# A change to a kernel

A Trainium2 kernel in Tile. Each change is traced through the code before it is run; then its result is given, and at the end why.

## The inputs

From the reference program:

~~~python
D_MODEL = 1024
BATCH = 1
SEQ = 512
DEPTH = 1
SSM_GROUP = 16
SSM_WIDTH = D_MODEL // 2
SSM_GROUPS = SSM_WIDTH // SSM_GROUP
SSM_STATE = 64
CONV_WIDTH = D_MODEL
CONV_K = 3
D_FF = 4 * D_MODEL
NORM_EPS = 1e-6
DT_MIN = 1e-3
DT_MAX = 1e-1
SPLIT_SIZES = (SSM_WIDTH, CONV_WIDTH, CONV_WIDTH, CONV_WIDTH, D_MODEL, D_MODEL)
IN_COLS = sum(SPLIT_SIZES)
SPLIT_POINTS = tuple(int(v) for v in np.cumsum(SPLIT_SIZES)[:-1])
CTX_LEN = 256
GRID_W = 64
MIX_W = D_MODEL
F_W = MIX_W // 2
F_GROUPS = 4
F_GROUP_W = F_W // F_GROUPS
DN_W = MIX_W - F_W
DN_HEADS = 4
DK = DN_W // DN_HEADS
DV = DN_W // DN_HEADS
QK_W = DN_HEADS * DK
V_W = DN_HEADS * DV
CONV_CH = 2 * QK_W + V_W
W_IN = F_W + CONV_CH + V_W + 4 * DN_HEADS
CHUNK = 64
N_GROUPS = 4
EXPERTS_PER_GROUP = 8
N_EXPERTS = N_GROUPS * EXPERTS_PER_GROUP
TOP_K = 2
D_EXPERT = D_MODEL // 2
MOE_BLOCK = 128
EPS = 1e-6
_drawn_inputs = setup_inputs
def setup_inputs(seed=0):
    out = dict(first_inputs(seed))
    for name, value in second_inputs(seed + 1).items():
        if name != "x":
            out[name + "_2"] = value
    return out
def setup_inputs(seed=0):
    import zlib
    import numpy as np
    out = dict(_drawn_inputs(seed))
    spreads = {}
    factors = {'lam_re': 64.0,
     'lam_im': 30.208,
     'log_dt': 28.752,
     'ssm_b_re': 39.779,
     'ssm_b_im': 31.544,
     'ssm_c_re': 38.712,
     'ssm_c_im': 40.552,
     'conv_b': 4.546,
     'norm_mlp_g': 2.725,
     'ctx_2': 5.347,
     'c_ctx_2': 8.0,
     'b_mod_2': 4.131,
     'norm1_g_2': 7.313,
     'onorm_g_2': 8.0,
     'norm2_g_2': 4.418,
     'b_group_2': 8.0,
     'b_router_2': 25.938,
     'final_g_2': 8.456}
    for name, (base, spread) in spreads.items():
        noise = np.random.default_rng([zlib.crc32(name.encode()), seed]).standard_normal(out[name].shape)
        drawn = base * np.exp(spread * noise) if base else spread * noise
        out[name] = __import__('jax').numpy.asarray(drawn.astype(out[name].dtype))
    for name, factor in factors.items():
        out[name] = (out[name] * factor).astype(out[name].dtype)
    return out
~~~

## The kernel

This version passes the check below. Parts that the changes do not touch are left out, as marked.

~~~python
import math
import numpy as np
from contextlib import ExitStack
import concourse.bass as bass
from concourse import mybir
F32 = mybir.dt.float32
F32R = mybir.dt.float32r
I32 = mybir.dt.int32
AF = mybir.ActivationFunctionType
ALU = mybir.AluOpType
PSUM = bass.MemoryType.PSUM
P = 128
D = 1024
T = 512
# ... lines 15 to 21 stand in the diff
    f32 = np.float32
    p = np.arange(P)
    q = p % 64
    j64 = np.arange(64)
    j32 = np.arange(32)
    parts = {}
    parts["ident"] = np.eye(P)
    same = (p[:, None] // 64) == (p[None, :] // 64)
    parts["triF"] = same & (p[:, None] <= p[None, :])
    parts["triB"] = same & (p[:, None] >= p[None, :])
    parts["same"] = same
    parts["triS"] = p[:, None] < p[None, :]
    parts["mS0"] = j64[None, :] < q[:, None]
    parts["mS1"] = j64[None, :] > q[:, None]
    parts["mI0"] = j64[None, :] >= q[:, None]
    parts["mI1"] = j64[None, :] <= q[:, None]
    r = p % 32
    parts["i32"] = j32[None, :] == r[:, None]
    for s in (1, 2, 4, 8, 16):
        up = ((r[:, None] // (2 * s)) == (j32[None, :] // (2 * s))) \
            & ((r[:, None] // s) % 2 == 0) & ((j32[None, :] // s) % 2 == 1)
        lo = ((r[:, None] // (2 * s)) == (j32[None, :] // (2 * s))) \
            & ((r[:, None] // s) % 2 == 1) & ((j32[None, :] // s) % 2 == 0)
        if s == 1:
            parts["l1_0"], parts["l1_1"] = -1.0 * lo, -1.0 * up
        else:
# ... lines 48 to 54 stand in the diff
        cols += v.shape[1]
    out["c_pack"] = np.concatenate([v.astype(f32) for v in parts.values()], 1)
    sel = np.zeros((8, 8, P), f32)
    for i in range(8):
        sel[i, i] = 1.0
    out["c_sel"] = sel.reshape(8, 8 * P)
    def cs(num, den):
        a = 2 * np.pi * ((num % den).astype(np.float64)) / den
        return np.cos(a).astype(f32), np.sin(a).astype(f32)
    c, s = cs(p[:, None] * p[None, :], P)
    out["c_dft1"] = np.concatenate([c, s], 1)
    t = np.arange(256)
    d2 = np.zeros((P, 2, 2, 2, 256), f32)
    for par in range(2):
        c, s = cs(t[:, None] * (2 * t[None, :] + par), T)
# ... lines 70 to 75 left out
class Kern:
    def __init__(self, tc, es, ins):
        self.tc, self.nc, self.es, self.ins = tc, tc.nc, es, ins
        self.n = 0
        self.fillers = []
    def nm(self, s):
        self.n += 1
        return f"{s}_{self.n}"
    def pool(self, name, bufs=1, space=None, es=None, **kw):
        es = es or self.es
        if space is None:
            return es.enter_context(self.tc.tile_pool(name=name, bufs=bufs, **kw))
        return es.enter_context(self.tc.tile_pool(name=name, bufs=bufs, space=space, **kw))
# ... lines 89 to 99 left out
    def weights(self, w, r0, kt, c0, cols):
        nc = self.nc
        W = self.wp.tile([P, 8, 256], F32, tag="w", bufs=2, name=self.nm("w"))
        nc.sync.dma_start(
            W[:, :kt, :cols], w[r0:r0 + kt * P, c0:c0 + cols].rearrange("(k p) c -> p k c", p=P))
        for c in range(0, cols, P):
            H = self.wp.tile([P, 8, P], F32R, tag="wh", bufs=2, name=self.nm("wh"))
            L = self.wp.tile([P, 8, P], F32R, tag="wl", bufs=2, name=self.nm("wl"))
            nc.scalar.copy(H[:, :kt], W[:, :kt, c:c + P])
            self.lsub.tensor_sub(L[:, :kt], W[:, :kt, c:c + P], f(H[:, :kt]))
            yield H, L
    def acc3(self, ps, H, L, aH, aL, kt, sl=slice(None)):
        nc = self.nc
        for k in range(kt):
            nc.tensor.matmul(ps, H[:, k], aH[:, k, sl], start=(k == 0), stop=False)
            nc.tensor.matmul(ps, H[:, k], aL[:, k, sl], start=False, stop=False)
        for k in range(kt):
            nc.tensor.matmul(ps, L[:, k], aH[:, k, sl], start=False, stop=(k == kt - 1))
    def dense(self, w, aH, aL, consume, c0, ncols, r0=0, kt=8, fill=0):
        m = 0
        for c in range(c0, c0 + ncols, 256):
            for H, L in self.weights(w, r0, kt, c, 256):
                ps = self.pp.tile([P, T], F32, tag="acc", bufs=3, name=self.nm("acc"))
# ... lines 123 to 126 left out
    def split(self, src, H, L):
        self.nc.scalar.copy(H, src)
        self.nc.vector.tensor_sub(L, src, f(H))
    def rsqrt(self, out, v, w, q, scale, eps):
        nc = self.nc
        nc.vector.tensor_scalar(w, v, scale, eps, op0=ALU.mult, op1=ALU.add)
# ... lines 133 to 137 left out
    def exp_small(self, pool, out, x, shape, tag):
        nc = self.nc
        k = pool.tile(shape, F32, tag=tag + "k", name=self.nm("ek"))
        r = pool.tile(shape, F32, tag=tag + "r", name=self.nm("er"))
        x0 = pool.tile(shape, F32, tag=tag + "x", name=self.nm("ex"))
        ki = pool.tile(shape, I32, tag=tag + "i", name=self.nm("ei"))
# ... lines 144 to 161 left out
    def setup(self):
        nc = self.nc
        ins = self.ins
        self.cp = self.pool("const")
        self.wes = ExitStack()
        self.es.enter_context(self.wes)
        self.wp = self.pool("wts", es=self.wes, side="right")
        self.pp = self.pool("ps", space=PSUM, es=self.ppes)
        self.lsub = nc.vector
        pk = self.cp.tile([P, ins["c_pack"].shape[1]], F32, name="pk")
        nc.scalar.dma_start(pk, ins["c_pack"])
        self.c = {k: pk[:, o:o + n] for k, (o, n) in COFF.items()}
        self.ident = self.c["ident"]
        self.ones = self.cp.tile([P, P], F32, name="ones")
        nc.vector.memset(self.ones, 1.0)
        tes = ExitStack()
        tp = self.pool("setup", es=tes)
        rows = [("b_in", 44), ("norm_mix_g", 8), ("conv_b", 8), ("conv_w", 24), ("norm_mlp_g", 8),
# ... lines 180 to 185 left out
        for name, n in rows:
            a = ins[name]
            while len(a.shape) > 2:
                a = a[0]
            if len(a.shape) == 2:
# ... lines 191 to 201 left out
        pt = self.pp.tile([P, T], F32, tag="tp", bufs=1, name=self.nm("tp"))
        nc.tensor.transpose(pt[:, :32], lr, self.ident[:32, :32])
        nc.vector.tensor_copy(self.lam, pt[:, :32])
# ... lines 205 to 208 left out
        for nm_, o, n in (("group", 0, 4), ("router", 4, 32)):
            nc.scalar.dma_start(self.wr[:, :, o:o + n], ins[f"w_{nm_}_2"][0].rearrange("(k p) c -> p k c", p=P))
            nc.scalar.dma_start(self.br[:, o:o + n], ins[f"b_{nm_}_2"].to_broadcast([P, n]))
    def transpose(self, out, in_, eng=None):
        nc = self.nc
        pt = self.pp.tile([P, T], F32, tag="tp", bufs=1, name=self.nm("tp"))
        nc.tensor.transpose(pt[:, :P], in_, self.ident)
        (eng or nc.vector).tensor_copy(out, pt[:, :P])
    def load_rows(self, ap, tag, pool=None):
        xt = (pool or self.ap_).tile([P, 4, D], F32, tag=tag, name=self.nm("xt"))
        for t in range(4):
            (self.nc.sync, self.nc.scalar)[t % 2].dma_start(xt[:, t], ap[t * P:(t + 1) * P, :])
        return xt
    def to_cols(self, xt, take):
        for k in range(KD):
            pt = self.pp.tile([P, T], F32, tag="acc", bufs=3, name=self.nm("acc"))
            for t in range(4):
                self.nc.tensor.transpose(pt[:, t * P:(t + 1) * P], xt[:, t, k * P:(k + 1) * P], self.ident)
            take(k, pt)
    def load_x(self, ap):
        nc = self.nc
        ss, rr, rw, rq = (self.cp.tile([P, 4], F32, name="x" + n) for n in ("ss", "rr", "rw", "rq"))
        xt = self.load_rows(ap, "D")
        for t in range(4):
            sq = self.a2.tile([P, D], F32, tag="F", name=f"sq{t}")
            nc.scalar.activation(sq, xt[:, t], AF.Square, accum_out=ss[:, t:t + 1])
        self.rsqrt(rr, ss, rw, rq, 1.0 / D, 1e-6)
        xn = self.ap_.tile([P, 4, D], F32, tag="E", name="xn")
        for t in range(4):
            nc.vector.tensor_scalar(xn[:, t], xt[:, t], rr[:, t:t + 1], None, op0=ALU.mult)
        g = self.v["norm_mix_g"]
        def take(k, pt):
            nc.scalar.activation(self.aH[:, k], pt, AF.Copy, scale=g[:, k:k + 1])
            nc.vector.scalar_tensor_tensor(
                self.aL[:, k], pt, g[:, k:k + 1], f(self.aH[:, k]), op0=ALU.mult, op1=ALU.subtract)
        self.to_cols(xn, take)
    def s5_prep(self, kp, sp):
        nc, ins = self.nc, self.ins
# ... lines 247 to 250 left out
        ldt, dt, mag, th, k, r, x2, s4, c4, tmp = (t(n) for n in
            ("ldt", "dt", "mag", "th", "kk", "rr", "x2", "s4", "c4", "tmp"))
        for g2 in range(2):
            src = ins["log_dt"][0].rearrange("(j g) -> g j", g=2)[g2:g2 + 1, :]
            nc.scalar.dma_start(ldt[64 * g2:64 * g2 + 64, :], src.to_broadcast([64, 16]))
        V = nc.vector
# ... lines 257 to 261 left out
        V.tensor_scalar(k, k, MAGIC, None, op0=ALU.subtract)
# ... lines 263 to 269 left out
        V.tensor_scalar(q, r, 0.25, None, op0=ALU.mult)
# ... lines 271 to 275 left out
        V.scalar_tensor_tensor(s4, s4, 1.0, q, op0=ALU.add, op1=ALU.mult)
# ... lines 277 to 281 left out
        V.tensor_scalar(c4, c4, 1.0, None, op0=ALU.add)
# ... lines 283 to 312 left out
        V.tensor_tensor(fa, abB, f(ph).unsqueeze(2).broadcast_to(FS), op=ALU.mult)
        V.tensor_scalar(fb, fa, MAGIC, MAGIC, op0=ALU.add, op1=ALU.subtract)
        V.tensor_sub(fa, fa, fb)
        V.tensor_tensor(fb, abB, pl.unsqueeze(2).broadcast_to(FS), op=ALU.mult)
# ... lines 317 to 353 left out
    def s5(self, sp, u, zH, zL):
        nc = self.nc
        V, G = nc.vector, nc.gpsimd
        S = [P, T]
        def t(tag, bufs=1):
            return sp.tile(S, F32, tag=tag, bufs=bufs, name=self.nm(tag))
        st = {}
        for j in range(16):
# ... lines 362 to 368 left out
            sn, cs = t("sn", 2), t("cs", 2)
# ... lines 370 to 387 left out
            zr, zi = m2, m4
# ... lines 389 to 415 left out
    def block1(self):
        nc, ins = self.nc, self.ins
        V, A = nc.vector, nc.scalar
        B = [P, KD, T]
# ... lines 420 to 428 left out
        xH, xL = self.aH, self.aL
# ... lines 430 to 444 left out
        cH = ap_.tile(B, F32R, tag="D", name="cH")
        cL = ap_.tile(B, F32R, tag="E", name="cL")
        cw, cb = self.v["conv_w"], self.v["conv_b"]
# ... lines 448 to 490 left out
            s = tp.tile([P, T], F32, tag="sg", bufs=2, name=self.nm("sg"))
# ... lines 492 to 498 left out
        mH = ap_.tile(B, F32R, tag="D", name="mH")
        mL = ap_.tile(B, F32R, tag="E", name="mL")
        def take_gs(m, ps):
            s = tp.tile([P, T], F32, tag="sg", bufs=2, name=self.nm("sg"))
# ... lines 503 to 510 left out
        self.hT = hT = hp.tile(B, F32, tag="hT", name="hT")
# ... lines 512 to 525 left out
                s = tp.tile([P, T], F32, tag="sg", bufs=2, name=self.nm("sg"))
# ... lines 527 to 533 left out
        xp = self.pool("ctxk", es=fes)
# ... lines 535 to 537 left out
            fH = ap_.tile(B, F32R, tag="D", name=self.nm("fH"))
            fL = ap_.tile(B, F32R, tag="E", name=self.nm("fL"))
            def take_f(m, ps):
                r = tp.tile([P, T], F32, tag="sg", bufs=2, name=self.nm("sg"))
# ... lines 542 to 546 left out
                ps = self.pp.tile([P, T], F32, tag="acc", bufs=3, name=self.nm("acc"))
                nc.tensor.matmul(ps, self.ones, sq, start=True, stop=True)
                w = tp.tile([P, T], F32, tag="sg", bufs=2, name=self.nm("sg"))
# ... lines 550 to 552 left out
                s = tp.tile([P, T], F32, tag="sg", bufs=2, name=self.nm("sg"))
# ... lines 554 to 560 left out
                            s = tp.tile([P, T], F32, tag="sg", bufs=2, name=self.nm("sg"))
# ... lines 562 to 570 left out
        nc, ins = self.nc, self.ins
# ... lines 572 to 600 left out
    def mod(self):
        nc, ins = self.nc, self.ins
        with ExitStack() as es:
            mp = self.pool("mod", es=es)
# ... lines 605 to 608 left out
            pt = self.pp.tile([P, T], F32, tag="tp", bufs=1, name=self.nm("tp"))
# ... lines 610 to 620 left out
            for n in range(3):
# ... lines 622 to 632 left out
                rows = mp.tile([P, 512], F32, tag="rows", bufs=1, name=self.nm("rows"))
# ... lines 634 to 637 left out
                pt = self.pp.tile([P, T], F32, tag="tp", bufs=1, name=self.nm("tp"))
# ... lines 639 to 645 left out
    def gates(self, dp, aH, aL, nt):
        nc = self.nc
        V, A = nc.vector, nc.scalar
        S = [P, nt, 8]
        ps = self.pp.tile([P, T], F32, tag="acc", bufs=3, name=self.nm("acc"))
        for t in range(nt):
            o = ps[:, 16 * t:16 * t + 16]
            sl = slice(t * P, (t + 1) * P)
# ... lines 654 to 657 left out
        pv = ps[:, :16 * nt].rearrange("p (t c) -> p t c", c=16)
        def t_(n):
            return dp.tile(S, F32, tag=n, name=self.nm(n))
# ... lines 661 to 666 left out
        A.activation(e, e, AF.Ln, bias=1.0)
        V.scalar_tensor_tensor(g, gx, 0.0, e, op0=ALU.max, op1=ALU.add)
        V.tensor_tensor(g, g, self.ea.unsqueeze(1).broadcast_to(S), op=ALU.mult)
        V.tensor_scalar(g, g, -1.0, None, op0=ALU.mult)
        return beta, g
    def delta(self, dp, nt, kT, k_tok, v_tok, beta, g, qT, Sb, fresh, E, oT):
        nc = self.nc
        V, A, M = nc.vector, nc.scalar, nc.tensor
# ... lines 675 to 679 left out
        def t_(tag, shape, dt=F32, bufs=1):
            return dp.tile(shape, dt, tag=tag, bufs=bufs, name=self.nm(tag))
        def q_(name):
            return self.pp.tile([P, T], F32, tag="q", bufs=4, name=self.nm(name))
        c = self.c
        S8 = [P, nt, 8]
        ps = q_("gc")
# ... lines 687 to 695 left out
        V.tensor_tensor(egl, gl_ps, gc, op=ALU.subtract)
# ... lines 697 to 700 left out
        pt = self.pp.tile([P, T], F32, tag="tp", bufs=1, name=self.nm("tp"))
# ... lines 702 to 709 left out
        for hd in range(8):
# ... lines 711 to 715 left out
            for par in range(2):
                sl = slice(64 * par, 64 * par + 64)
# ... lines 718 to 727 left out
        A.activation(Zf, Zf, AF.Exp, scale=-1.0)
        Zv = Z.rearrange("p (d h) t j -> p d (h t) j", d=2)
        def pairs(aT, bT, out, mask, scale):
            for b in range(banks):
                ps = q_("kk")
                for h in range(b * hpb, (b + 1) * hpb):
                    for t in range(nt):
                        for par in range(2):
                            o = ps[64 * par:64 * par + 64, ((h - b * hpb) * nt + t) * 64:][:, :64]
                            sl = slice(t * P + 64 * par, t * P + 64 * par + 64)
                            M.matmul(o, aT[:, h, sl], bT[:, h, sl], start=True, stop=True,
                                     tile_position=(0, 64 * par), skip_group_check=True)
                hs = slice(b * hpb * nt, (b + 1) * hpb * nt)
# ... lines 741 to 754 left out
        D, Dt, Pq = inv[:, 0], inv[:, 1], inv[:, 2]
        for q in range(4):
            sl = slice(32 * q, 32 * q + 32)
# ... lines 758 to 763 left out
        V.tensor_tensor(Df, Df, i32b, op=ALU.add)
        V.transpose(Dt.rearrange("p d a j -> p (d a j)"), D.rearrange("p d a j -> p (d a j)"))
        nb2 = (2 * HT * 32) // 512
        def small(lhs, rhs, name):
            res = [q_(name) for _ in range(nb2)]
            for i in range(2 * HT):
                d, a = divmod(i, HT)
                for q in range(4):
                    sl = slice(32 * q, 32 * q + 32)
# ... lines 773 to 796 left out
        for q in range(4):
            sl = slice(32 * q, 32 * q + 32)
            V.tensor_copy(U[sl, :, :, 32 * (q % 2):32 * (q % 2) + 32], Dt[sl])
        for step in range(2):
            res = [q_("cp") for _ in range(nb2)]
            for i in range(2 * HT):
                d, a = divmod(i, HT)
                for par in range(2):
# ... lines 805 to 807 left out
                    if step == 0:
                        lhs, rhs, rows = m[src, d, a, 32 * d:32 * d + 32], Dt[src, d, a], src
                    else:
                        lhs, rhs, rows = D[dst, d, a], Pq[dst, d, a], dst
                    M.matmul(res[b][dst, o:o + 32], lhs, rhs, start=True, stop=True,
                             tile_position=(rows.start, dst.start), skip_group_check=True)
            for d in range(2):
                for par in range(2):
                    dst = slice(64 * par + 32 * d, 64 * par + 32 * d + 32)
                    for b in range(nb2):
# ... lines 818 to 820 left out
                        pv = res[b].rearrange("p (a j) -> p a j", j=32)[dst, lo - b * 16:hi - b * 16]
# ... lines 822 to 836 left out
        for h in range(4):
            for par in range(2):
                sl = slice(64 * par, 64 * par + 64)
# ... lines 840 to 854 left out
        if oT is not None:
            oT = oT()
        S = None if fresh else Sb[0]
        vb = t_("m", [P, nt, 512])
        for r in range(nch):
            fc = {0: r, 1: nch - 1 - r}
            es = t_("egr", [P, 4], bufs=2)
            for d in range(2):
                t, par = divmod(fc[d], 2)
                sl = slice(64 * par, 64 * par + 64)
                V.tensor_copy(es[sl], egl[sl, t, 4 * d:4 * d + 4])
            vn = self.pp.tile([P, T], F32, tag="tp", bufs=1, name=self.nm("vn"))
            for d in range(2):
                t, par = divmod(fc[d], 2)
                sl = slice(64 * par, 64 * par + 64)
# ... lines 870 to 873 left out
            if S is not None:
                for h in range(4):
                    hv = slice(h * P, (h + 1) * P)
                    for d in range(2):
                        t, par = divmod(fc[d], 2)
                        sl = slice(64 * par, 64 * par + 64)
# ... lines 880 to 888 left out
            for d in range(2):
                t, par = divmod(fc[d], 2)
                sl = slice(64 * par, 64 * par + 64)
# ... lines 892 to 903 left out
            if qT is not None:
                for d in range(2):
                    t, par = divmod(fc[d], 2)
                    sl = slice(64 * par, 64 * par + 64)
# ... lines 908 to 919 left out
                    pv = po[:, :256].rearrange("p (h j) -> p h j", h=4)
# ... lines 921 to 930 left out
        ps = self.pp.tile([P, T], F32, tag="tp", bufs=1, name=self.nm("tp"))
        nc.tensor.matmul(ps[:, :n], self.ones, sq, start=True, stop=True)
        self.rsqrt(rs, ps[:, :n], sq, q, 1.0, 1e-6)
        nc.vector.scalar_tensor_tensor(a, a, scale, rs, op0=ALU.mult, op1=ALU.mult)
    def tok(self, src, dst, nt, h):
        nc = self.nc
        pt = self.pp.tile([P, T], F32, tag="tp", bufs=1, name=self.nm("tp"))
# ... lines 938 to 940 left out
    def ctx_path(self, xp):
        nc, ins = self.nc, self.ins
        V, A = nc.vector, nc.scalar
# ... lines 944 to 950 left out
        xp = self.pool("ctx", es=ces)
# ... lines 952 to 966 left out
        for k in range(KD):
            pt = self.pp.tile([P, T], F32, tag="tp", bufs=1, name=self.nm("tp"))
# ... lines 969 to 977 left out
        for p_ in pads:
            V.memset(p_[:, 0:1], 0.0)
            V.memset(p_[:, n + 1:], 0.0)
        for h in range(8):
# ... lines 982 to 984 left out
            ps = self.pp.tile([P, T], F32, tag="acc", bufs=3, name=self.nm("acc"))
# ... lines 986 to 999 left out
            else:
                A.activation(o, o, AF.Silu)
                self.tok(o, v_tok, nt, h - 4)
# ... lines 1003 to 1006 left out
        with ExitStack() as des:
            dp = self.pool("cdl", es=des)
            E = dp.tile([P, 8, n], F32, name="cE")
            S1 = dp.tile([P, 8, P], F32, name="cS1")
            yield from self.delta(dp, nt, kT, k_tok, v_tok, beta, g, None, (self.S0, S1), True, E, None)
    def x_path(self):
        nc, ins = self.nc, self.ins
        V, A, M = nc.vector, nc.scalar, nc.tensor
        B = [P, KD, T]
        nt = 4
        hT, hp = self.hT, self.hp
        xp = self.pool("xp", es=self.wes, side="right")
# ... lines 1019 to 1022 left out
        x2d = self.dr.tile([P, KD, T], F32, name="x2d")
        def y_():
            return xp.tile([P, T], F32, tag="y", bufs=2, name=self.nm("y"))
        def acc_():
            return self.pp.tile([P, T], F32, tag="acc", bufs=3, name=self.nm("acc"))
# ... lines 1028 to 1030 left out
        xH = xp.tile(B, F32R, tag="B", name="hxH")
        xL = xp.tile(B, F32R, tag="C", name="hxL")
        fes = ExitStack()
        fp = self.pool("fp", es=fes)
        r1, r2, rw, rq = (fp.tile([P, T], F32, name=n) for n in ("r1", "r2", "rw", "rq"))
        ps = acc_()
        M.matmul(ps, self.ones, self.sqa, start=True, stop=True)
        self.rsqrt(r1, ps, rw, rq, 1.0 / D, 1e-6)
        ps = acc_()
        M.matmul(ps, self.ones, self.sqb, start=True, stop=True)
# ... lines 1041 to 1044 left out
        for k in range(KD):
            V.scalar_tensor_tensor(hT[:, k], hT[:, k], gF[:, k:k + 1], r1, op0=ALU.mult, op1=ALU.mult)
            y = y_()
            V.tensor_mul(y, hT[:, k], r2)
            V.tensor_scalar(y, y, G[:, k:k + 1], mx[:, k:k + 1], op0=ALU.mult, op1=ALU.add)
            self.split(y, xH[:, k], xL[:, k])
        nc.scalar.dma_start(x2d, hT)
        mxF = xp.tile([P, 2, 4, T], F32R, tag="mixF", name="mixF")
# ... lines 1053 to 1063 left out
        def take_f(m, ps):
            y = y_()
            A.copy(y, ps)
# ... lines 1067 to 1074 left out
            for b in range(2):
                p1 = acc_()
                for i in range(2):
                    sl = slice((2 * b + i) * P, (2 * b + i + 1) * P)
                    o = p1[:, 256 * i:256 * i + 256]
                    M.matmul(o, eH[:, sl], c1H, start=True, stop=False)
                    M.matmul(o, eH[:, sl], c1L, start=False, stop=False)
                    M.matmul(o, eL[:, sl], c1H, start=False, stop=True)
                pv = p1.rearrange("p (a b) -> p a b", b=256)
                A.copy(FH[:, 2 * b:2 * b + 2], pv)
                V.tensor_sub(FL[:, 2 * b:2 * b + 2], pv, f(FH[:, 2 * b:2 * b + 2]))
            p2 = acc_()
            for par in range(2):
                o = p2[:, 256 * par:256 * par + 256]
                k = 0
                for tau in range(2):
                    for cs in range(2):
                        fh = FH[:, 2 * par + tau, cs * P:(cs + 1) * P]
                        fl = FL[:, 2 * par + tau, cs * P:(cs + 1) * P]
                        M.matmul(o, fh, d2H[:, tau, par, cs], start=(k == 0), stop=False)
                        M.matmul(o, fh, d2L[:, tau, par, cs], start=False, stop=False)
                        M.matmul(o, fl, d2H[:, tau, par, cs], start=False, stop=(k == 3))
                        k += 1
            pv = p2.rearrange("p (a m) -> p m a", a=2)
            hv = mF[:, m].rearrange("p (m a) -> p m a", a=2)
            lv = mFl[:, m].rearrange("p (m a) -> p m a", a=2)
            A.activation(hv, pv, AF.Copy, scale=1.0 / 256)
            V.scalar_tensor_tensor(lv, pv, 1.0 / 256, f(hv), op0=ALU.mult, op1=ALU.subtract)
        self.dense(w, xH, xL, take_f, 0, 512)
        fes.close()
        des = ExitStack()
# ... lines 1106 to 1110 left out
        E = hp.tile([P, 8, T], F32, tag="hT", name="E")
        pad = dp.tile([P, 10, 66], F32, tag="pad", name="pad")
        nc.gpsimd.memset(pad, 0.0)
        def conv(tile_i, ps, out):
            A.copy(pad[:, 1:9, 1:65], ps.rearrange("p (a b) -> p a b", b=64))
# ... lines 1116 to 1124 left out
        def take_k(m, ps):
# ... lines 1126 to 1129 left out
            self.tok(kT[:, m], k_tok, nt, m)
# ... lines 1131 to 1135 left out
        def take_v(m, ps):
# ... lines 1137 to 1139 left out
            self.tok(y, v_tok, nt, m)
        self.dense(w, xH, xL, take_k, 1024, 512)
        beta, g = self.gates(dp, xH, xL, nt)
        self.dense(w, xH, xL, take_q, 512, 512)
        self.dense(w, xH, xL, take_v, 1536, 512)
        S1 = dp.tile([P, 8, P], F32, tag="pad", name="S1")
        late = {}
        def oT_():
            late["o"] = dp.tile([P, 4, T], F32, tag="qT", name="oT")
            return late["o"]
        self.fillers.append(self.delta(dp, nt, kT, k_tok, v_tok, beta, g, qT, (self.S0, S1), False, E, oT_))
# ... lines 1151 to 1153 left out
        self.dense(w, xH, xL, take_z, 2048, 512, fill=2)
        self.drain_fillers()
        oT = late["o"]
        mxO = xp.tile([P, 2, 4, T], F32R, tag="B", name="mixO")
        mO, mOl = mxO[:, 0], mxO[:, 1]
        on = self.v["onorm_g_2"]
        for h in range(4):
            sq, rs, q = (hp.tile([P, T], F32, tag="sq" + t, name=self.nm("on" + t)) for t in "abc")
            A.activation(sq, oT[:, h], AF.Square)
            ps = acc_()
            M.matmul(ps, self.ones, sq, start=True, stop=True)
            V.tensor_mul(oT[:, h], oT[:, h], zd[:, h])
            self.rsqrt(rs, ps, sq, q, 1.0 / P, 1e-6)
            V.scalar_tensor_tensor(rs, oT[:, h], on[:, 0:1], rs, op0=ALU.mult, op1=ALU.mult)
            self.split(rs, mO[:, h], mOl[:, h])
        des.close()
        h3 = hp.tile(B, F32, tag="hT", name="h3")
# ... lines 1171 to 1189 left out
        ps = acc_()
        M.matmul(ps, self.ones, sq, start=True, stop=True)
        r3, rw, rq = (hp.tile([P, T], F32, tag="sq" + t, name=self.nm("r3" + t)) for t in "bac")
        self.rsqrt(r3, ps, rw, rq, 1.0 / D, 1e-6)
        G2 = self.cp.tile([P, 8], F32, name="gm")
        V.tensor_scalar(G2, mx[:, 32:40], 1.0, None, op0=ALU.add)
        V.tensor_mul(G2, G2, self.v["norm2_g_2"])
        xm = xp.tile(B, F32, tag="C", name="xmT")
        for k in range(KD):
            V.tensor_mul(xm[:, k], h3[:, k], r3)
            V.tensor_scalar(xm[:, k], xm[:, k], G2[:, k:k + 1], mx[:, 24 + k:25 + k], op0=ALU.mult, op1=ALU.add)
        self.route(xm, h3)
    def route(self, xm, h3):
# ... lines 1203 to 1214 stand in the diff
        for t in range(4):
            for k in range(KD):
                M.matmul(lg_ps[:, 36 * t:36 * t + 36], xm[:, k, t * P:(t + 1) * P], self.wr[:, k],
                         start=(k == 0), stop=(k == KD - 1))
        for t in range(4):
            for hf in range(2):
                ps = self.pp.tile([P, T], F32, tag="acc", bufs=3, name=self.nm("acc"))
# ... lines 1222 to 1229 stand in the diff
                for k in range(4):
                    M.transpose(ps[:, k * P:(k + 1) * P], h3[:, 4 * hf + k, t * P:(t + 1) * P], self.ident)
                A.copy(acc[:, t, 512 * hf:512 * hf + 512], ps)
        cnt = [0]
        def t_(*shape, dt=F32):
            cnt[0] += 1
            return xp.tile([P, *shape], dt, name=f"rt{cnt[0]}")
        L = t_(4, 36)
        V.tensor_tensor(L, lg_ps[:, :144].rearrange("p (t c) -> p t c", c=36),
                        self.br.unsqueeze(1).broadcast_to([P, 4, 36]), op=ALU.add)
        X = mybir.AxisListType.X
        iota = self.c["iota"]
        def bc(a, n):
            return a.unsqueeze(2).broadcast_to([P, 4, n])
        def first_max(a, n):
            m, q, pm, oh = t_(4), t_(4, n), t_(4), t_(4, n)
            V.tensor_reduce(m, a, axis=X, op=ALU.max)
            V.tensor_tensor(q, a, bc(m, n), op=ALU.is_equal)
            V.scalar_tensor_tensor(q, q, -100.0, iota[:, :n].unsqueeze(1).broadcast_to([P, 4, n]),
                                   op0=ALU.mult, op1=ALU.add)
            V.tensor_reduce(pm, q, axis=X, op=ALU.min)
            V.tensor_tensor(oh, q, bc(pm, n), op=ALU.is_equal)
            return m, oh
        def softmax(a, m, n):
            e, s = t_(4, n), t_(4)
            V.tensor_tensor(e, a, bc(m, n), op=ALU.subtract)
            A.activation(e, e, AF.Exp)
            V.tensor_reduce(s, e, axis=X, op=ALU.add)
# ... lines 1258 to 1260 left out
        def pick(e, oh, n):
            q, s = t_(4, n), t_(4)
            V.tensor_mul(q, e, oh)
            V.tensor_reduce(s, q, axis=X, op=ALU.add)
# ... lines 1265 to 1268 left out
        el = t_(4, 4, 8)
        elg = t_(4, 8)
        ogB = og.unsqueeze(3).broadcast_to(S4)
# ... lines 1272 to 1276 left out
        e2 = t_(4, 8)
        V.scalar_tensor_tensor(e2, o1, -3e38, elg, op0=ALU.mult, op1=ALU.add)
        _, o2 = first_max(e2, 8)
        pe = softmax(elg, m1, 8)
        p1, p2 = pick(pe, o1, 8), pick(pe, o2, 8)
        den = t_(4)
        V.tensor_add(den, p1, p2)
        V.reciprocal(den, den)
        V.tensor_mul(den, den, pgt)
        V.tensor_mul(p1, p1, den)
        V.tensor_mul(p2, p2, den)
        w12, oh12 = t_(4, 8), t_(4, 8)
        V.tensor_tensor(w12, o1, bc(p1, 8), op=ALU.mult)
        V.tensor_tensor(e2, o2, bc(p2, 8), op=ALU.mult)
        V.tensor_add(w12, w12, e2)
        V.tensor_add(oh12, o1, o2)
# ... lines 1293 to 1300 stand in the diff
                M.matmul(rk[:, 32 * t:32 * t + 32], self.ones if s < t else self.c["triS"], mk[:, s],
                         start=(s == 0), stop=(s == t))
        for s in range(4):
            M.matmul(rk[:, 128:160], self.ones, mk[:, s], start=(s == 0), stop=(s == 3))
        V.scalar_tensor_tensor(self.rank, rk[:, :128].rearrange("p (t e) -> p t e", e=32), 1.0, mk,
                               op0=ALU.add, op1=ALU.mult)
        V.tensor_scalar(self.rank, self.rank, -1.0, None, op0=ALU.add)
        ov, q = t_(32), t_(32)
        V.tensor_scalar(ov, rk[:, 128:160], 64.0, None, op0=ALU.is_gt)
# ... lines 1310 to 1332 stand in the diff
                tl = wp.tile([P, 2048], F32, tag="ew", bufs=NW, name=self.nm("ew"))
                nc.sync.dma_start(tl.rearrange("p (k c) -> p k c", k=n),
# ... lines 1335 to 1427 stand in the diff
        self.ppes = ExitStack()
        self.es.enter_context(self.ppes)
        self.dr = self.pool("dram", space=bass.MemoryType.DRAM)
        self.mod5 = self.dr.tile([1, D], F32, name="mod5")
        self.setup()
        self.block1()
        self.x_path()
        self.ppes.close()
        self.moe(out)
_INS = ["x", "norm_mix_g", "w_in", "b_in", "lam_re", "lam_im", "log_dt", "ssm_b_re", "ssm_b_im", "ssm_c_re",
        "ssm_c_im", "ssm_d", "w_glu_a", "w_glu_b", "conv_w", "conv_b", "w_conv_out", "w_out", "norm_mlp_g", "w_ff1",
        "w_ff2", "norm_final_g", "c_2", "ctx_2", "c_ctx_2", "w_mod_2", "b_mod_2", "norm1_g_2", "w_in_2", "conv_w_2",
        "a_log_2", "dt_bias_2", "onorm_g_2", "w_out_2", "norm2_g_2", "w_group_2", "b_group_2", "w_router_2",
        "b_router_2", "w_gate_2", "w_up_2", "w_down_2", "final_g_2"]
_OUT = (1, T, D)
def build(tc, ins, out):
    with ExitStack() as es:
        Kern(tc, es, ins).run(out)
def kernel(**inputs):
# ... lines 1447 to 1450 left out
    arrays, ins = {}, {}
    data = {n: np.ascontiguousarray(inputs[n]) for n in _INS}
    data.update(CONSTS)
    for name, a in data.items():
        arrays[f"in_{name}_dram"] = a
        ins[name] = nc.dram_tensor(f"in_{name}_dram", a.shape, mybir.dt.from_np(a.dtype), kind="ExternalInput").ap()
# ... lines 1457 to 1461 left out
~~~

## The check

Each version is built for the chip and then run in the instruction-level simulator with its race detector on. The run must end, and the outputs must be finite and agree with the reference within bounds. A version can fail by a data race, a semaphore race, a deadlock, NaN or inf, wrong values, a read of memory that it has not written, or a refusal by the build. The simulator fills memory that was never written with NaN and refuses most reads of bytes that still belong to an earlier tile. Tile gives a tile its slot at its first write; tiles of one tag take their slots in the order in which the code first writes them, while other ready work may be reordered; a deadlock over slots is found when the kernel is built.

## Change 1, to the kernel above

~~~diff
--- before.py
+++ after.py
@@ -15,7 +15,8 @@
 KD = D // P
 MAGIC = 1.5 * 2.0 ** 23
 FILL = 1
-NW = 9
+NW = 10
+INLINE = 2
 def f(t):
     return t.bitcast(F32)
 def consts_np():
@@ -48,7 +49,8 @@
             parts[f"l{s}_0"], parts[f"l{s}_1"] = up, lo
     parts["pm"] = np.stack([(p // 16) % 2 == 0, (p // 16) % 2 == 1], 1)
     parts["ab"] = np.tile(np.concatenate([np.arange(32) * 16, np.arange(16)]), (P, 1))
-    parts["iota"] = np.tile(np.arange(64), (P, 1))
+    parts["iota"] = np.tile(np.arange(T), (P, 1))
+    parts["tok"] = np.stack([p + P * t - T for t in range(4)], 1)
     out, off, cols = {}, {}, 0
     for k, v in parts.items():
         off[k] = (cols, v.shape[1])
@@ -1203,12 +1205,15 @@
         nc, ins = self.nc, self.ins
         V, A, M = nc.vector, nc.scalar, nc.tensor
         rp = self.pool("rt")
-        self.xmH = mH = rp.tile([P, 4, D], F32R, name="xmH")
-        self.xmL = mL = rp.tile([P, 4, D], F32R, name="xmL")
+        self.xm = rp.tile([P, 4, D], F32, name="xm")
         self.acc = acc = rp.tile([P, 4, D], F32, name="x3")
         self.rank = rp.tile([P, 4, 32], F32, name="rank")
-        self.wtr = rp.tile([P, 4, 32, 2], F32R, name="wtr")
-        self.extra = rp.tile([1, 32], I32, name="extra")
+        self.vals = vals = rp.tile([P, 4, 16, 6], F32R, name="vals")
+        self.extra = rp.tile([1, 33], I32, name="extra")
+        self.idxf = rp.tile([P, 16], F32, name="idxf")
+        self.idx = rp.tile([P, 16], I32, name="idx")
+        self.wsl = rp.tile([P, 16], F32, name="wsl")
+        self.xmd = self.dr.tile([T + 1, D], F32, name="xmd")
         es = ExitStack()
         xp = self.pool("rtmp", es=es)
         lg_ps = self.pp.tile([P, T], F32, tag="tp", bufs=1, name="lg")
@@ -1222,8 +1227,11 @@
                 for k in range(4):
                     M.transpose(ps[:, k * P:(k + 1) * P], xm[:, 4 * hf + k, t * P:(t + 1) * P], self.ident)
                 cs = slice(512 * hf, 512 * hf + 512)
-                A.copy(mH[:, t, cs], ps)
-                V.tensor_sub(mL[:, t, cs], ps, f(mH[:, t, cs]))
+                A.copy(self.xm[:, t, cs], ps)
+            nc.sync.dma_start(self.xmd[t * P:(t + 1) * P, :], self.xm[:, t])
+        zr = xp.tile([1, D], F32, name="zr")
+        nc.gpsimd.memset(zr, 0.0)
+        nc.sync.dma_start(self.xmd[T:T + 1, :], zr)
         for t in range(4):
             for hf in range(2):
                 ps = self.pp.tile([P, T], F32, tag="q", bufs=4, name=self.nm("x3"))
@@ -1293,8 +1301,10 @@
         mk, wt = t_(4, 32), t_(4, 32)
         for a, b in ((mk, oh12), (wt, w12)):
             V.tensor_tensor(a.rearrange("p t (g e) -> p t g e", g=4), ogB, b.unsqueeze(2).broadcast_to(S4), op=ALU.mult)
-        V.tensor_copy(self.wtr[:, :, :, 0], wt)
-        V.tensor_sub(self.wtr[:, :, :, 1], wt, f(self.wtr[:, :, :, 0]))
+        V.tensor_copy(vals[:, :, :, 0:2], self.c["tok"].unsqueeze(2).unsqueeze(3).broadcast_to([P, 4, 16, 2]))
+        w2 = wt.rearrange("p t (a e) -> p t a e", e=2)
+        V.tensor_copy(vals[:, :, :, 2::2], w2)
+        V.tensor_sub(vals[:, :, :, 3::2], w2, f(vals[:, :, :, 2::2]))
         rk = self.pp.tile([P, T], F32, tag="q", bufs=4, name="rk")
         for t in range(4):
             for s in range(t + 1):
@@ -1310,23 +1320,47 @@
         for b in range(2, 8):
             V.tensor_scalar(q, rk[:, 128:160], 64.0 * b, None, op0=ALU.is_gt)
             V.tensor_add(ov, ov, q)
-        V.tensor_copy(self.extra, ov[0:1])
+        V.tensor_copy(self.extra[:, :32], ov[0:1])
+        V.tensor_reduce(q[0:1, 0:1], ov[0:1], axis=X, op=ALU.max)
+        V.tensor_copy(self.extra[:, 32:33], q[0:1, 0:1])
+        for p0, n in ((0, 2), (2, 14)):
+            ps = self.pp.tile([P, T], F32, tag="acc", bufs=3, name=self.nm("sl"))
+            for a in range(n):
+                oh = self.onehot(xp, p0 + a)
+                for t in range(4):
+                    M.matmul(ps[:, 6 * a:6 * a + 6], oh[:, t].rearrange("p e s -> p (e s)"), vals[:, t, p0 + a],
+                             start=(t == 0), stop=(t == 3))
+            pv = ps[:, :6 * n].rearrange("p (a c) -> p a c", c=6)
+            sl = slice(p0, p0 + n)
+            V.tensor_scalar(self.idxf[:, sl], pv[:, :, 0], float(T), None, op0=ALU.add)
+            V.tensor_copy(self.idx[:, sl], self.idxf[:, sl])
+            for i in range(2):
+                hs = slice(64 * i, 64 * i + 64)
+                V.tensor_reduce(self.wsl[hs, sl], pv[hs, :, 2 + 2 * i:4 + 2 * i], axis=X, op=ALU.add)
         es.close()
         self.wes.close()
+    def onehot(self, pool, pair):
+        oh = pool.tile([P, 4, 2, 64], F32R, tag="oh", bufs=2, name=self.nm("oh"))
+        self.nc.vector.tensor_tensor(
+            oh, self.c["iota"][:, :64].unsqueeze(1).unsqueeze(1).broadcast_to([P, 4, 2, 64]),
+            self.rank[:, :, 2 * pair:2 * pair + 2].unsqueeze(3).broadcast_to([P, 4, 2, 64]), op=ALU.is_equal)
+        return oh
     def moe(self, out):
         nc, ins, tc = self.nc, self.ins, self.tc
         V, A, M = nc.vector, nc.scalar, nc.tensor
         X = mybir.AxisListType.X
-        mp = self.pool("moe")
-        wp = self.pool("ew")
+        mp = self.pool("moe", reuse_waits="tile")
+        wp = self.pool("ew", reuse_waits="tile")
         pp = self.pool("mps", space=PSUM)
-        xH, xL, acc = self.xmH, self.xmL, self.acc
+        acc = self.acc
         wg, wu, wd = (ins[f"w_{n}_2"][0] for n in ("gate", "up", "down"))
         iota = self.c["iota"]
         m5 = mp.tile([P, D], F32, name="m5")
-        nc.scalar.dma_start(m5, self.mod5.to_broadcast([P, D]))
         fg = mp.tile([P, D], F32, name="fg")
-        nc.scalar.dma_start(fg, ins["final_g_2"].rearrange("(a d) -> a d", a=1).to_broadcast([P, D]))
+        def t_(tag, shape, dt=F32, bufs=1):
+            return mp.tile(shape, dt, tag=tag, bufs=bufs, name=self.nm(tag))
+        def p_(tag, bufs):
+            return pp.tile([P, 512], F32, tag=tag, bufs=bufs, name=self.nm(tag))
         def load(e):
             ts = []
             for w, k0, n in ((wu, 0, 4), (wg, 0, 4), (wu, 4, 4), (wg, 4, 4), (wd, 0, 2), (wd, 2, 2)):
@@ -1335,93 +1369,149 @@
                                   w[e, k0 * P:(k0 + n) * P].rearrange("(k p) c -> p k c", p=P))
                 ts.append(tl.rearrange("p (k c) -> p k c", k=n))
             return ts
-        def gather(rank, ne):
-            ns = 64 * ne
-            oh = mp.tile([P, 4, 2, 64], F32R, tag="oh", bufs=2, name=self.nm("oh"))[:, :, :ne]
-            V.tensor_tensor(oh, iota.unsqueeze(1).unsqueeze(1).broadcast_to([P, 4, ne, 64]),
-                            rank.unsqueeze(3).broadcast_to([P, 4, ne, 64]), op=ALU.is_equal)
-            xs = mp.tile([P, 8, P], F32, tag="xs", bufs=2, name=self.nm("xs"))
+        def fetch(p):
+            xt = t_("xt", [P, D], bufs=2)
+            nc.gpsimd.indirect_dma_start(
+                out=xt, out_offset=None, in_=self.xmd,
+                in_offset=bass.IndirectOffsetOnAxis(ap=self.idx[:, p:p + 1], axis=0))
+            return xt
+        def columns(xt):
+            xs = t_("xs", [P, 8, P], bufs=2)
             for hf in range(2):
-                ps = pp.tile([P, 512], F32, tag="ga", bufs=2, name=self.nm("ga"))
+                ps = p_("xt", 2)
                 for k in range(4):
                     kk = 4 * hf + k
-                    o = ps[:, k * ns:(k + 1) * ns]
-                    for t in range(4):
-                        r = oh[:, t].rearrange("p e s -> p (e s)")
-                        M.matmul(o, xH[:, t, kk * P:(kk + 1) * P], r, start=(t == 0), stop=False)
-                        M.matmul(o, xL[:, t, kk * P:(kk + 1) * P], r, start=False, stop=(t == 3))
-                A.copy(xs[:, 4 * hf:4 * hf + 4, :ns], ps[:, :4 * ns].rearrange("p (k s) -> p k s", k=4))
-            oT = mp.tile([P, T], F32R, tag="oT", bufs=2, name=self.nm("oT"))
-            pt = pp.tile([P, 512], F32, tag="tr", bufs=1, name=self.nm("tr"))
-            for t in range(4):
-                M.transpose(pt[:ns, t * P:(t + 1) * P], f(oh[:, t].rearrange("p e s -> p (e s)")), self.ident)
-            V.tensor_copy(oT[:ns], pt[:ns, :])
-            return oh, xs, oT
-        def expert(e, ws, oh, i, xs, yf):
-            pw = pp.tile([P, 512], F32, tag="tr", bufs=1, name=self.nm("tr"))
-            for t in range(4):
-                M.matmul(pw[:64, 0:2], oh[:, t, i], self.wtr[:, t, e], start=(t == 0), stop=(t == 3))
-            wsl = mp.tile([64, 1], F32, tag="wsl", bufs=2, name=self.nm("wsl"))
-            V.tensor_reduce(wsl, pw[:64, 0:2], axis=X, op=ALU.add)
-            gu = pp.tile([P, 512], F32, tag="gu", bufs=2, name=self.nm("gu"))
-            s0 = slice(64 * i, 64 * i + 64)
+                    M.transpose(ps[:, k * P:(k + 1) * P], xt[:, kk * P:(kk + 1) * P], self.ident)
+                A.copy(xs[:, 4 * hf:4 * hf + 4], ps.rearrange("p (k s) -> p k s", k=4))
+            return xs
+        def gate_up(ws, xs, s0):
+            gu = p_("gu", 2)
             for k in range(8):
                 for j in range(2):
-                    M.matmul(gu[64 * j:64 * j + 64], xs[:, k, s0], ws[2 * (k // 4) + j][:, k % 4],
+                    M.matmul(gu[64 * j:64 * j + 64], xs[:, k, s0:s0 + 64], ws[2 * (k // 4) + j][:, k % 4],
                              start=(k == 0), stop=(k == 7), tile_position=(0, 64 * j), skip_group_check=True)
-            sg = mp.tile([64, 512], F32, tag="sg", bufs=2, name=self.nm("sg"))
+            sg = t_("sg", [64, 512], bufs=2)
             A.activation(sg, gu[64:], AF.Silu)
-            hid = mp.tile([64, 512], F32, tag="hid", bufs=2, name=self.nm("hid"))
-            V.scalar_tensor_tensor(hid, gu[:64], wsl, sg, op0=ALU.mult, op1=ALU.mult)
-            pt = pp.tile([P, 512], F32, tag="tr", bufs=1, name=self.nm("tr"))
+            hid = t_("hid", [64, 512], bufs=2)
+            V.tensor_mul(hid, gu[:64], sg)
+            return hid
+        def hidden(hid):
+            pt = p_("tr", 1)
             for q in range(4):
                 M.transpose(pt[:, q * 64:(q + 1) * 64], hid[:, q * P:(q + 1) * P], self.ident[:64, :64])
-            hT = mp.tile([P, 4, 64], F32, tag="hT", bufs=2, name=self.nm("hT"))
+            hT = t_("hT", [P, 4, 64], bufs=2)
             V.tensor_copy(hT, pt[:, :256].rearrange("p (k s) -> p k s", k=4))
-            dn = pp.tile([P, 512], F32, tag="dn", bufs=1, name=self.nm("dn"))
+            return hT
+        def down(ws, hT, wsl, yf, i):
+            rows = slice(64 * i, 64 * i + 64)
+            dn = p_("dn", 1)
             for q in range(4):
                 for j in range(2):
                     M.matmul(dn[64 * j:64 * j + 64], hT[:, q], ws[4 + q // 2][:, q % 2, 512 * j:512 * j + 512],
                              start=(q == 0), stop=(q == 3), tile_position=(0, 64 * j), skip_group_check=True)
             for j in range(2):
-                A.copy(yf[64 * i:64 * i + 64, 512 * j:512 * j + 512], dn[64 * j:64 * j + 64])
-        def combine(yf, oT, ns):
+                cs = slice(512 * j, 512 * j + 512)
+                A.activation(yf[rows, cs], dn[64 * j:64 * j + 64], AF.Copy, scale=wsl)
+        def halves(yf, ns):
+            yH = t_("yH", [P, D], F32R)
+            yL = t_("yL", [P, D], F32R)
             V.tensor_mul(yf[:ns], yf[:ns], m5[:ns])
-            yH = mp.tile([P, D], F32R, tag="yH", name=self.nm("yH"))
-            yL = mp.tile([P, D], F32R, tag="yL", name=self.nm("yL"))
             A.copy(yH[:ns], yf[:ns])
             V.tensor_sub(yL[:ns], yf[:ns], f(yH[:ns]))
-            for t in range(4):
+            return yH, yL
+        def combine(oT, y, ns, ts):
+            yH, yL = y
+            for t in ts:
                 for j in range(2):
                     cs = slice(512 * j, 512 * j + 512)
-                    ps = pp.tile([P, 512], F32, tag="cb", bufs=2, name=self.nm("cb"))
+                    ps = p_("cb", 2)
                     M.matmul(ps, oT[:ns, t * P:(t + 1) * P], yH[:ns, cs], start=True, stop=False)
                     M.matmul(ps, oT[:ns, t * P:(t + 1) * P], yL[:ns, cs], start=False, stop=True)
                     V.tensor_add(acc[:, t, cs], acc[:, t, cs], ps)
-        for e in range(0, 32, 2):
-            oh, xs, oT = gather(self.rank[:, :, e:e + 2], 2)
-            yf = mp.tile([P, D], F32, tag="yf", bufs=2, name=self.nm("yf"))
-            for i in range(2):
-                ws = load(e + i)
-                expert(e + i, ws, oh, i, xs, yf)
-                nx = nc.values_load(self.extra[0:1, e + i:e + i + 1], min_val=0, max_val=7)
-                with tc.If(nx > 0):
-                    rc = mp.tile([P, 4, 1], F32, tag="rc", name=self.nm("rc"))
-                    V.tensor_copy(rc, self.rank[:, :, e + i:e + i + 1])
-                    with tc.For_i(0, nx, 1):
+        def block(e, ws, rc):
+            oh = t_("oh1", [P, 4, 64])
+            V.tensor_tensor(oh, iota[:, :64].unsqueeze(1).broadcast_to([P, 4, 64]), rc.broadcast_to([P, 4, 64]),
+                            op=ALU.is_equal)
+            xs = t_("xs1", [P, 8, 64])
+            pw = p_("tr", 1)
+            for t in range(4):
+                M.matmul(pw[:64, :6], oh[:, t], f(self.vals[:, t, e // 2]), start=(t == 0), stop=(t == 3))
+            ps = p_("xt", 2)
+            for k in range(8):
+                for t in range(4):
+                    M.matmul(ps[:, k * 64:(k + 1) * 64], self.xm[:, t, k * P:(k + 1) * P], oh[:, t],
+                             start=(t == 0), stop=(t == 3))
+            A.copy(xs, ps.rearrange("p (k s) -> p k s", k=8))
+            w1 = t_("w1", [64, 2])
+            i = e % 2
+            V.tensor_scalar(w1[:, 0:1], pw[:64, 0:1], float(T), None, op0=ALU.add)
+            V.tensor_reduce(w1[:, 1:2], pw[:64, 2 + 2 * i:4 + 2 * i], axis=X, op=ALU.add)
+            oT = t_("oT1", [64, T], F32R)
+            V.tensor_scalar(oT, iota[:64], w1[:, 0:1], None, op0=ALU.is_equal)
+            hT = hidden(gate_up(ws, xs, 0))
+            yf = t_("yf1", [64, D])
+            down(ws, hT, w1[:, 1:2], yf, 0)
+            combine(oT, halves(yf, 64), 64, range(4))
+        engs = [mybir.EngineType.PE, mybir.EngineType.DVE, mybir.EngineType.Activation]
+        xts = [fetch(0), fetch(1)]
+        nc.scalar.dma_start(m5, self.mod5.to_broadcast([P, D]))
+        nc.scalar.dma_start(fg, ins["final_g_2"].rearrange("(a d) -> a d", a=1).to_broadcast([P, D]))
+        xs = columns(xts[0])
+        late = None
+        done = None
+        for e in range(33):
+            p, i = divmod(e, 2)
+            if e < 32:
+                ws = load(e)
+                hid = gate_up(ws, xs, 64 * i)
+            if late is not None:
+                w0, h0, e0 = late
+                p0, i0 = divmod(e0, 2)
+                if i0 == 0:
+                    yf = t_("yf", [P, D], bufs=2)
+                down(w0, h0, self.wsl[64 * i0:64 * i0 + 64, p0:p0 + 1], yf, i0)
+                if i0 == 1:
+                    oT = t_("oT", [P, T], F32R, bufs=2)
+                    V.tensor_scalar(oT, iota, self.idxf[:, p0:p0 + 1], None, op0=ALU.is_equal)
+                    done = oT, halves(yf, P)
+            if e < 32:
+                late = ws, hidden(hid), e
+                if i == 1:
+                    if p + 2 < 16:
+                        xts.append(fetch(p + 2))
+                    if p + 1 < 16:
+                        xs = columns(xts[p + 1])
+                if done is not None:
+                    combine(*done, P, (0, 1) if i == 0 else (2, 3))
+                    if i == 1:
+                        done = None
+                nx = nc.values_load(self.extra[0:1, e:e + 1], engines=engs, min_val=0, max_val=7)
+                with ExitStack() as ies:
+                    for b in range(INLINE):
+                        ies.enter_context(tc.If(nx > b))
+                        rc = t_("rc", [P, 4, 1])
+                        V.tensor_scalar(rc, self.rank[:, :, e:e + 1], -64.0 * (b + 1), None, op0=ALU.add)
+                        block(e, ws, rc)
+            else:
+                combine(*done, P, range(4))
+        most = nc.values_load(self.extra[0:1, 32:33], min_val=0, max_val=7)
+        with tc.If(most > INLINE):
+            for e in range(32):
+                nx = nc.values_load(self.extra[0:1, e:e + 1], min_val=0, max_val=7)
+                with tc.If(nx > INLINE):
+                    ws = load(e)
+                    rc = t_("rc", [P, 4, 1])
+                    V.tensor_scalar(rc, self.rank[:, :, e:e + 1], -64.0 * INLINE, None, op0=ALU.add)
+                    with tc.For_i(INLINE, nx, 1):
                         V.tensor_scalar(rc, rc, -64.0, None, op0=ALU.add)
-                        oh1, xs1, oT1 = gather(rc, 1)
-                        yf1 = mp.tile([P, D], F32, tag="yf", bufs=2, name=self.nm("yf"))
-                        expert(e + i, ws, oh1, 0, xs1, yf1)
-                        combine(yf1, oT1, 64)
-            combine(yf, oT, P)
+                        block(e, ws, rc)
         ss, rr, rw, rq = (mp.tile([P, 4], F32, name="f" + n) for n in ("ss", "rr", "rw", "rq"))
         for t in range(4):
-            y = mp.tile([P, D], F32, tag="yf", bufs=2, name=self.nm("fy"))
+            y = t_("yf", [P, D], bufs=2)
             A.activation(y, acc[:, t], AF.Square, accum_out=ss[:, t:t + 1])
         self.rsqrt(rr, ss, rw, rq, 1.0 / D, 1e-6)
         for t in range(4):
-            y = mp.tile([P, D], F32, tag="yf", bufs=2, name=self.nm("fy"))
+            y = t_("yf", [P, D], bufs=2)
             V.scalar_tensor_tensor(y, acc[:, t], rr[:, t:t + 1], fg, op0=ALU.mult, op1=ALU.mult)
             (nc.sync, nc.scalar)[t % 2].dma_start(out[t * P:(t + 1) * P, :], y)
     def run(self, out):
~~~

### Trace

1. Hunks in order.
   - Constants: `NW = 10`, `INLINE = 2`; `iota` widens to 512 columns; `tok` holds p+128t-512.
   - `route` buffers: `xm`, `vals`, `extra` [1,33], `idxf`, `idx`, `wsl`, and the DRAM tile `xmd` with 513 rows. `xmH`, `xmL` and `wtr` go.
   - `route` body: rows are written to `xmd` with a zero row 512; `vals` is filled; slot tables come from `onehot` matmuls in PSUM tag `acc`.
   - `moe`: an indirect fetch replaces the gather. Pools take `reuse_waits="tile"`. PSUM tags are `xt` 2, `gu` 2, `tr` 1, `dn` 1, `cb` 2.
   - `moe` loop: 33 trips, with down delayed by one expert and combine split over two trips; overflow blocks sit in nested `tc.If`; a last guarded `For_i` handles the rest.

2. Is the slot table right? A used slot of pair p0 sums one token's `tok`, p+128t-512; adding `float(T)` gives the token number. An empty slot sums to 0 and gives 512, the zero row. Columns 2::2 are 2 and 4 (high halves for experts 0 and 1 of the pair), and 3::2 are 3 and 5 (low halves). The read `pv[hs, :, 2 + 2 * i:4 + 2 * i]` takes 2:4 for i=0 and 4:6 for i=1, which matches. `oh` has 128 columns, e times 64 plus s, so partitions 64 to 127 are the odd expert, agreeing with `hs`. The largest `tok` magnitude, 512, is a small integer. The table closes as correct.

3. Do the slot groups disturb each other in one bank? For n=14 they use 84 of 512 columns. Each group runs t=0..3 to its end before the next `start`. The Trainium skill's PSUM page says a first matmul clears bits over the bank but not data; finished groups keep their sums. Closed.

4. Who writes what `fetch` reads? `xmd` rows 0 to 511 come from four DMAs of `self.xm[:, t]`, issued after both halves of `A.copy(self.xm[:, t, cs], ps)`, and row 512 comes from `zr`, memset first. `idx` columns 0 to 15 are written in two slices, 0:2 and 2:16. `xmd` is a pool tile, so the read depends on those writes. Index 512 is inside 513 rows. Closed.

5. PSUM in `moe`: 2+2+1+1+2 = 8 banks, after `self.ppes.close()`. It fits exactly. In `block`, `pw` has tag `tr` with one slot and `hidden` takes `tr` again; `w1` reads `pw` twice before `hidden(...)` is written, so that release comes earlier. Closed.

6. Operand legality. `down` scales `dn[64 * j:...]`, in PSUM, by `wsl` rows 64*i0 in SBUF into `yf[rows]`. `V.tensor_mul(hid, gu[:64], sg)` has one PSUM input, which the PSUM page allows. The indirect DMA is issued from GpSimd, as required. The Ifs inside the loop load `nx` on PE, DVE and Activation, and `block` issues only on those three. Whether `reuse_waits` changes anything cannot be read off the printed lines.

7. Weight slots: ten for six tiles per expert. Tile 6e+j needs tile 6e+j-10 released. For `gate_up(e)` the tiles 6e..6e+3 need 6e-10..6e-7, that is tiles 2 to 5 of expert e-2. Tiles 4 and 5 are last read by `down` in trip e-1, before trip e. Tiles 6e+4 and 6e+5 need tiles 0 and 1 of expert e-1, last read by `gate_up(e-1)` or its If, also before. With e=2: tile 15 needs tile 5, read by `down` of expert 0 in trip 1. No cycle here.

8. Other delayed tiles. `late` keeps `hT` of expert e across the If of trip e, which allocates `hT` for b=0 and b=1. Tag `hT` has two slots. Trip 0: `hidden` makes hT#0, live until `down` in trip 1. The If makes hT#1 (slot 2), then for b=1 hT#2, which needs the release of the oldest free slot. hT#1 is read only in block b=0 and can be released, so hT#2 may take that slot if slots come from a free pool. The Tile text speaks of a free pool, so this does not by itself close a cycle.

9. Is the same true of `yH` and `yL`? `halves` makes them by `t_("yH", [P, D], F32R)` with the default `bufs=1`, and both the main path and `block` call it. Here there is one slot only.
   - Trip 0: `late` is None, `done` None.
   - Trip 1: `late` is expert 0, i0=0, so only `down`; `done` stays None.
   - Trip 2: `late` is expert 1, i0=1: `done = oT, halves(yf, P)` writes yH#k and yL#k. Then `combine(*done, P, (0, 1) ...)` since i=0; `done` is not cleared, as `if i == 1: done = None` does not hold.
   - Still trip 2, the If: `block(2, ws, rc)` ends in `combine(oT, halves(yf, 64), 64, range(4))`, whose `A.copy(yH[:ns], yf[:ns])` is the first write of yH#k+1.
   - Trip 3: i=1, `combine(*done, P, (2, 3))` reads yH#k and yL#k again.
   So yH#k+1 needs the only slot while yH#k still has readers written later in the code.

   Block tiles in the first two trips also use the tag, but nothing in `done` is alive then.

10. Could trip 3's matmuls be moved ahead of the If and free yH#k? Each of them first writes a new `p_("cb", 2)` tile. The block in the If makes eight `cb` tiles per b (t=0..3, j=0..1), sixteen for both, all written in the code earlier than trip 3's. Tiles of one tag are first written in code order, so trip 3's `cb` tiles follow the If's. The If's `cb` matmuls read yH#k+1, which waits for yH#k's release, which waits for trip 3's matmuls. The ring is closed. The two `cb` slots do not help, since the order is by first write. The If also schedules as a discrete unit, and its contents are built whatever `nx` is at run time, so routing without overflow does not avoid this.

11. `oT` and `yf` against this pattern: the block uses `oT1` and `yf1`, so those main-path tiles are not shared. Only `yH` and `yL` cross the If with a single slot. The same meeting recurs on every even trip from 2 to 30; trip 32 has no If.

12. Weighing: the index tables, DRAM rows, banks and weight slots hold. The one certain fault is the single-slot `yH`/`yL` held by `done` over the If of trip 2, independent of data and found when slots are assigned. It comes before any value is computed. The expected outcome is a slot deadlock reported at build.

Verdict before the run: it deadlocks (chance of passing: 4 in 100).

### Result

The version deadlocked.

~~~text
DeadlockException: Deadlock detected!
Tile oT_1864_13513 (needed by I-13514, InstTensorScalarPtr from kernel.py::1475) is waiting for a slot of tag 'oT' of pool 'moe' (bufs=2); all of that tag's slots are held by oT_1592_12131, oT_1728_12822.
Tile xt_1662_12479 (needed by I-12482, InstDMACopy from kernel.py::1374) is waiting for a slot of tag 'xt' of pool 'moe' (bufs=2); all of that tag's slots are held by xt_1454_11427, xt_1530_11804.
Tile hT_1480_11574 (needed by I-11498, BassTileConditionalBlock from kernel.py::1489) is waiting for a slot of tag 'hT' of pool 'moe' (bufs=2); only 1 of that tag's slots is held (by hT_1468_11484), but this control-flow block can't start until as many are free as its body uses.
Tile ew_1521_11760 (needed by I-11761, InstDMACopy from kernel.py::1368) is waiting for a slot of tag 'ew' of pool 'ew' (bufs=10); all of that tag's slots are held by ew_1458_11446, ew_1459_11448, ew_1460_11450, ew_1461_11452, ew_1462_11454, ew_1463_11456, ew_1517_11752, ew_1518_11754, ew_1519_11756, ew_1520_11758.
If the tiles on a line above must be live at the same time, raise bufs= for their tag or give some of them another tag.
  line 1548, in kernel: with tile.TileContext(nc) as tc:
~~~

## Trying a fix

The conditional-block line names the fault. Counting names in trip 0, ew_1458 to ew_1463 are expert 0's weights, hT_1468 is the tile kept in `late`, and hT_1480 is made by `block` for b=0. The If also contains b=1's `hT`. Its body therefore wants both slots free, while hT_1468 waits for `down` in trip 1, whose later steps queue behind the If. The ew, xt and oT lines are the queue behind it: ew_1517 to ew_1520 are expert 1's first four weights, and ew_1521 needs a slot whose reader is that If. Delaying `down` set this off, and step 8 wrongly let it pass. The If needs an `hT` tag of its own. Steps 9 and 10 show the same slip for `yH` and `yL`: `done` must be spent before the If, which needs no space.

~~~diff
--- before.py
+++ after.py
@@ -1396,9 +1396,9 @@
             V.tensor_mul(hid, gu[:64], sg)
             return hid
-        def hidden(hid):
+        def hidden(hid, tag="hT", bufs=2):
             pt = p_("tr", 1)
             for q in range(4):
                 M.transpose(pt[:, q * 64:(q + 1) * 64], hid[:, q * P:(q + 1) * P], self.ident[:64, :64])
-            hT = t_("hT", [P, 4, 64], bufs=2)
+            hT = t_(tag, [P, 4, 64], bufs=bufs)
             V.tensor_copy(hT, pt[:, :256].rearrange("p (k s) -> p k s", k=4))
             return hT
@@ -1449,5 +1449,5 @@
             oT = t_("oT1", [64, T], F32R)
             V.tensor_scalar(oT, iota[:64], w1[:, 0:1], None, op0=ALU.is_equal)
-            hT = hidden(gate_up(ws, xs, 0))
+            hT = hidden(gate_up(ws, xs, 0), "hT1", 1)
             yf = t_("yf1", [64, D])
             down(ws, hT, w1[:, 1:2], yf, 0)
@@ -1483,7 +1483,6 @@
                         xs = columns(xts[p + 1])
                 if done is not None:
-                    combine(*done, P, (0, 1) if i == 0 else (2, 3))
-                    if i == 1:
-                        done = None
+                    combine(*done, P, range(4))
+                    done = None
                 nx = nc.values_load(self.extra[0:1, e:e + 1], engines=engs, min_val=0, max_val=7)
                 with ExitStack() as ies:
~~~

No tile of a tag that an If first writes should now stay live across it: `late` keeps `hT` while `block` uses `hT1`, and all four `combine` rows finish with `yH` and `yL` before the If of each even trip. The kept `yf`, `xs` and `xt` tiles have tags that `block` does not use. `hT1` adds 1 KiB per partition. Values past the deadlock were never checked, so a hidden fault in the fetch, the slot table or the nested blocks remains the main risk. Chance of passing: 77 in 100.

The patched version passed the check.

The run confirms that the patch clears the build and the values agree; the patched version was not run on a chip. It cures the fault. No run tested its two parts alone. "`done` must be spent before the If" is too strong: separate `yH` and `yL` tags for `block` would do, for more space. Nor was a tag of its own the one cure for `hT`: the message also offers a higher `bufs=`. `block` does use the tag name `xt`, but in the PSUM pool, where the kept `xt` tile of pool `moe` holds no slot. The patch gives up splitting `combine` over two trips.

## Why change 1 failed

The rule comes from the message: a control-flow block starts only when each tag has as many free slots as its whole body uses, less those that its tiles already hold. That nested blocks are included is inferred: b=0 alone makes one `hT`, and one slot was free. The count stops at `bufs`, since the patch passed with one `hT1` slot for two blocks. In the passing kernel `hT` also had `bufs=2`, but `expert` issued the `dn` matmuls that read `hT` before the If, and the body held one `expert` call.

On a chip. The build stops while the instructions are being ordered, so no program exists and nothing reaches a chip.

The trace in hindsight. The outcome was right but rested on a wrong cause: the trace's verdict took `yH` and `yL` in trip 2, while the message names `hT` in trip 0. Step 8 is false: it held the right tag, but "this does not by itself close a cycle" fails, since the If cannot start until both slots that its body uses are free, whether or not the second block's tile could reuse the first's slot. Step 12's "The one certain fault is the single-slot `yH`/`yL`" is false with it. The hold of steps 9 to 11 follows from the code but is not in the message (not run alone); the patched version lacks it, since `combine` finishes before the If. Step 7's weight count stands.

To carry over. When a pipelined change delays a consumer past a Tile `If`, list each tag whose tile is live across it without being used in it and add the slots the whole body uses, every nested block counted up to `bufs`: the sum must not exceed `bufs`, since by the message the block starts only when the slots that its body still needs are free.
